# A change to a kernel

A Trainium2 kernel in raw Bass. Each change is traced through the code before it is run; then its result is given, and at the end why.

## The inputs

From the reference program:

~~~python
D_MODEL = 1024
BATCH = 1
SEQ = 256
DEPTH = 1
DEC_BATCH = 8
DEC_SEQ = 1
PAST_LEN = 2048
PAGE_SIZE = 128
POOL_WIDTH = 1024
POOL_WINDOWS = (2, 4, 8, 16)
POOL_GROUPS = len(POOL_WINDOWS)
POOL_GROUP_WIDTH = POOL_WIDTH // POOL_GROUPS
POOL_BUF = max(POOL_WINDOWS) - 1
RET_HEADS = 4
RET_QK_DIM = D_MODEL // RET_HEADS
RET_V_DIM = 2 * D_MODEL // RET_HEADS
RET_QK_WIDTH = RET_HEADS * RET_QK_DIM
RET_V_WIDTH = RET_HEADS * RET_V_DIM
RET_CHUNK = 128
ROPE_BASE = 10000.0
IN_SIZES = (POOL_WIDTH, RET_QK_WIDTH, RET_QK_WIDTH, RET_V_WIDTH, RET_V_WIDTH, D_MODEL, D_MODEL)
IN_WIDTH = sum(IN_SIZES)
IN_SPLITS = tuple(int(s) for s in np.cumsum(IN_SIZES)[:-1])
N_EXPERTS = 32
TOP_K = 4
D_EXPERT = D_MODEL
SWIGLU_LIMIT = 7.0
SWIGLU_ALPHA = 1.702
N_MOD = 6
EPS = 1e-6
kernel_name = "pool_retention_moe_adaln_decode_step"
_drawn_inputs = setup_inputs
def setup_inputs(seed: int = 0) -> dict:
    key = jax.random.key(seed)
    ks = jax.random.split(key, 24)
    f32 = jnp.float32
    D, E, F = D_MODEL, N_EXPERTS, D_EXPERT
    def nrm(k, shape, scale):
        return jax.random.normal(k, shape, f32) * scale
    return {
        "x_prompt": nrm(ks[0], (BATCH, SEQ, D), 1.0),
        "x_sample": nrm(ks[1], (DEC_BATCH, DEC_SEQ, D), 1.0),
        "c_prompt": nrm(ks[2], (BATCH, D), 1.0),
        "c_sample": nrm(ks[3], (DEC_BATCH, D), 1.0),
        "state_pool": nrm(ks[4], (DEPTH, DEC_BATCH, POOL_BUF, POOL_WIDTH), 1.0),
        "state_ret": nrm(ks[5], (DEPTH, DEC_BATCH, RET_HEADS, RET_QK_DIM, RET_V_DIM), 1.0),
        "w_ada": nrm(ks[6], (DEPTH, D, N_MOD * D), 0.5 * D ** -0.5),
        "b_ada": nrm(ks[7], (DEPTH, N_MOD * D), 0.02),
        "norm1_g": 1.0 + nrm(ks[8], (DEPTH, D), 0.1),
        "w_in": nrm(ks[9], (DEPTH, D, IN_WIDTH), D ** -0.5),
        "w_pool": nrm(ks[10], (DEPTH, POOL_GROUPS, POOL_GROUP_WIDTH, POOL_GROUP_WIDTH), POOL_GROUP_WIDTH ** -0.5),
        "pool_scale": 1.0 + nrm(ks[11], (DEPTH, POOL_WIDTH), 0.1),
        "w_up_pool": nrm(ks[12], (DEPTH, POOL_WIDTH, D), POOL_WIDTH ** -0.5),
        "w_up_ret": nrm(ks[13], (DEPTH, RET_V_WIDTH, D), RET_V_WIDTH ** -0.5),
        "w_out": nrm(ks[14], (DEPTH, D, D), D ** -0.5),
        "norm2_g": 1.0 + nrm(ks[15], (DEPTH, D), 0.1),
        "w_router": nrm(ks[16], (DEPTH, D, E), D ** -0.5),
        "b_router": nrm(ks[17], (DEPTH, E), 0.01),
        "w_expert_in": nrm(ks[18], (DEPTH, E, D, 2 * F), D ** -0.5),
        "b_expert_in": nrm(ks[19], (DEPTH, E, 2 * F), 0.01),
        "w_expert_out": nrm(ks[20], (DEPTH, E, F, D), F ** -0.5),
        "b_expert_out": nrm(ks[21], (DEPTH, E, D), 0.01),
        "final_norm_g": 1.0 + nrm(ks[22], (D,), 0.1),
    }
def setup_inputs(seed=0):
    import zlib
    import numpy as np
    out = dict(_drawn_inputs(seed))
    spreads = {}
    factors = {'pool_scale': 2.763, 'b_router': 7.716, 'b_expert_in': 29.991, 'b_expert_out': 36.611}
    for name, (base, spread) in spreads.items():
        noise = np.random.default_rng([zlib.crc32(name.encode()), seed]).standard_normal(out[name].shape)
        drawn = base * np.exp(spread * noise) if base else spread * noise
        out[name] = __import__('jax').numpy.asarray(drawn.astype(out[name].dtype))
    for name, factor in factors.items():
        out[name] = (out[name] * factor).astype(out[name].dtype)
    return out
~~~

## The kernel

This version passes the check below. Parts that the changes do not touch are left out, as marked.

~~~python
from contextlib import ExitStack
import numpy as np
import concourse.bass as bass
from concourse import mybir
F32 = mybir.dt.float32
F32R = mybir.dt.float32r
BF16 = mybir.dt.bfloat16
U32 = mybir.dt.uint32
I32 = mybir.dt.int32
ALU = mybir.AluOpType
ACT = mybir.ActivationFunctionType
AX = mybir.AxisListType.X
P = 128
D = 1024
KC = D // P
TP, TS = 256, 8
T = TP + TS
NB = 1 + TS
COL = 512
HEADS, QK, VD = 4, 256, 512
IN_W = 9 * D
NCH = IN_W // P
U0, Q0, K0, V0, G0, GA0, GB0 = 0, 8, 16, 24, 40, 56, 64
WINDOWS = (2, 4, 8, 16)
BUF = 15
E = 32
TOPK = 4
LIMIT, ALPHA, EPS = 7.0, 1.702, 1e-6
PAST = 2048
GROUP = 32
ADA_CHUNKS = 12
ADA_FIRST = 4
ADA_TURNED = (7, 4, 7)
IN_BLOCKS = IN_W // COL
IN_ORDER = (0, 1, 4, 5, 2, 3, 6, 7, 8, 9, 10, 11, 12, 13, 14, 15, 16, 17)
PLAIN = 10
STATES = 12
SPOTS = 4
V_TURNED = (4, 7, 5, 6)
RING = 3
PAD = 16
EXT = PAD + TP
POOL_GW = D // len(WINDOWS)
SKIP = 4096.0
SLOTS = 32
SIDES = P // SLOTS
QUARTER = D // SIDES
OVERS = 8
ITEMS = E + T * TOPK // SLOTS
SLOT_STEPS = 2
CHUNKS = 6
GAMMA = [float(np.exp(np.log(np.float32(1) - np.float32(2) ** np.float32(-5 - h)))) for h in range(HEADS)]
TILES = [(0, P), (P, P), (TP, TS)]
CONST = {}
# ... lines 55 to 61 left out
CONST_W = _at
EARLY_W = CONST["ones"][0] + P
def constant_table():
    t = np.zeros((P, CONST_W), np.float32)
    def put(name, a):
        a = np.asarray(a, np.float32).reshape(a.shape[0], -1)
        t[:a.shape[0], CONST[name][0]:CONST[name][0] + a.shape[1]] = a
# ... lines 69 to 81 left out
    put("eye8", np.tile(np.eye(TS).reshape(1, -1), (P, 1)))
    put("iota", np.tile(np.arange(P), (P, 1)))
    put("cntinv", np.tile(np.stack([1.0 / np.minimum(w, np.arange(TP) + 1) for w in WINDOWS]).reshape(1, -1), (P, 1)))
# ... lines 85 to 88 left out
    put("over", np.tile(SLOTS * np.arange(1, OVERS + 1), (P, 1)))
    put("slot", np.tile(np.arange(P) % SLOTS, (P, 1)))
    put("skip", np.full((P, 1), SKIP))
    put("eye96", np.tile(np.eye(E), (3, 1)))
    return t
def trunk_kernel(nc, x_prompt, x_sample, c_prompt, c_sample, state_pool, state_ret, w_ada, b_ada, norm1_g, w_in,
# ... lines 95 to 97 left out
    moe_rows = nc.dram_tensor("moe_rows", (T, D), F32, kind="Internal").ap()
    kept_rows = nc.dram_tensor("kept_rows", (2, NB, D), F32, kind="Internal").ap()
    ctx = ExitStack()
    with ctx:
        top = [(nc.sbuf_base + 63) // 64 * 64]
        def at(name, shape, offset, dt=F32):
            return nc.alloc_sbuf_tensor_at(name, shape, dt, offset=offset)
        def size(shape, dt=F32):
            return (int(np.prod(shape[1:])) * (2 if dt == BF16 else 4) + 31) // 32 * 32
        def new(name, shape, dt=F32):
            t = at(name, shape, top[0], dt)
            top[0] += size(shape, dt)
            return t
        dead_at = top[0] + 4 * CONST["ones"][0]
        ct = new("ct", [P, CONST_W])
        xT = new("xT", [P, KC, T])
# ... lines 114 to 205 left out
        x1_rows = new("x1_rows", [P, 3, D])
# ... lines 207 to 238 left out
        ps = ctx.enter_context(nc.psum_tensor("ps", [P, 8, 512], F32))
        def const(name, rows=P):
            a, w = CONST[name]
            return ct[0:rows, a:a + w]
        ident = const("ident")
        ones = const("ones")
        def over(ap, n):
            return ap.unsqueeze(1).broadcast_to([ap.shape[0], n, ap.shape[1]])
        def each(ap, n):
            return ap.unsqueeze(2).broadcast_to([ap.shape[0], ap.shape[1], n])
        def sem(name):
            return ctx.enter_context(nc.semaphore(name))
# ... lines 251 to 285 left out
        x1_turned, x1_copied = sem("x1_turned"), sem("x1_copied")
# ... lines 287 to 290 left out
        moe_cleared, out_bias_ready = sem("moe_cleared"), sem("out_bias_ready")
        xs_ready, xs_sample, xs_used = sem("xs_ready"), sem("xs_sample"), sem("xs_used")
        lt_ready, lt_turned, rstd3_ready = sem("lt_ready"), sem("lt_turned"), sem("rstd3_ready")
        rows_ready = sem("rows_ready")
# ... lines 295 to 300 left out
        hidden_taken, glu_ready, sig_ready, glu_step, act_ready = sem("hidden_taken"), sem("glu_ready"), sem("sig_ready"), sem("glu_step"), sem("act_ready")
# ... lines 302 to 313 left out
        def slot_of(i):
            return i % RING if i < shared else 2 - i % 2
        def nth_of(i):
            return sum(slot_of(m) == slot_of(i) for m in range(i + 1))
        slot_loads = [sum(slot_of(m) == s for m in range(len(order))) for s in range(RING)]
        def spot(i):
            half = slice(4 * (i % 2), 4 * (i % 2) + 4)
            return (vslot if i % SPOTS >= 2 else ring[0])[:, half, :]
        def ada_chunk(at_load, n):
            flat = ring[slot_of(at_load)][:].rearrange("p k n -> p (k n)")
            return flat.rearrange("p (k n) -> p k n", n=2 * D) if n < ADA_FIRST else flat
        def ada_source(n):
            if n < ADA_FIRST:
                return w_ada[0].rearrange("(k p) n -> p k n", p=P)[:, 2 * n:2 * n + 2, 0:2 * D]
            k = n - ADA_FIRST
            return w_ada[0, k * P:(k + 1) * P, 2 * D:6 * D]
        block = ctx.enter_context(nc.Block())
        @block.sync
        def _(sp):
            def columns(w, c):
                return w.rearrange("(k p) n -> p k n", p=P)[:, :, c * COL:(c + 1) * COL]
# ... lines 335 to 348 left out
            def fetch_state(i):
                b, hp = i // 2, i % 2
                if i >= SPOTS:
                    sp.wait_ge(st_stored[i % SPOTS], 16 * (i // SPOTS))
                    sp.wait_ge(so_done, (i - SPOTS) // 2 + 1)
                sp.dma_start(spot(i), state_ret[0, b, 2 * hp:2 * hp + 2].rearrange("h (c p) v -> p (h c) v", p=P)).then_inc(st_loaded[i % SPOTS], 16)
            def up(dst, ready, src, c):
                sp.dma_start(dst, columns(src, c)).then_inc(ready, 16)
# ... lines 357 to 397 left out
            def expert(e, j):
                if j < 4:
                    src = w_expert_in[0, e, 2 * P * j:2 * P * (j + 1)].rearrange("(p a) n -> p (a n)", a=2)
                else:
                    src = w_expert_out[0, e, COL * (j - 4):COL * (j - 3)].rearrange("(p a) n -> p (a n)", a=4)
                sp.dma_start(moe_ring[j][:].rearrange("p k n -> p (k n)"), src).then_inc(moe_loaded[j], 16)
# ... lines 404 to 419 left out
            for j in range(2):
                sp.wait_ge(chunk_used[j], items)
                sp.sem_inc(sp_pace, 1)
            sp.wait_ge(rows_free, items + 1)
            sp.sem_inc(sp_pace, 1)
            for t, (t0, n) in enumerate(TILES):
                sp.dma_start(y_in[t][0:n], moe_rows[t0:t0 + n]).then_inc(rows_in[t], 16)
            for t, (t0, n) in enumerate(TILES):
                sp.wait_ge(y_ready, t + 1)
# ... lines 429 to 437 left out
        def _(pe):
            def turn(out, in_):
                return nc.tensor.transpose(out, in_, ident[0:in_.shape[0], 0:in_.shape[0]])
            pe.wait_ge(const_in, 16)
# ... lines 442 to 452 left out
            pe.wait_ge(vec_in, 64)
            turn(ps[:, 6, 0:72], rows72[:]).then_inc(vec_turned, 1)
            def sum_squares(base):
                for k in range(KC):
                    pe.wait_ge(sq_ready, base + k + 1)
                    nc.tensor.matmul(ps[:, 6, 0:T], ones, sq[:, k % 2, :], start=(k == 0), stop=(k == KC - 1)).then_inc(sq_summed, 1)
            pe.wait_ge(c_copied, 1)
            def old_inputs_turned():
                pe.wait_ge(spool_in, 16)
                for g in range(2):
                    for k in range(4):
                        mm = turn(ps[:, 2 + g, k * 120:(k + 1) * 120], spool[:, (4 * g + k) * P:(4 * g + k + 1) * P])
                    mm.then_inc(pool_turned, 1)
# ... lines 466 to 482 left out
            def ada_columns(b):
                pe.wait_ge(ada_staged, b + 1)
                for j in range(4):
                    mm = turn(ps[:, ADA_TURNED[b], j * P:(j + 1) * P], mod_stage[b][:, j * P:(j + 1) * P])
                mm.then_inc(ada_turned, 1)
            def tails_turned():
                pe.wait_ge(pool_done, 1)
                for g in range(2):
                    for k in range(4):
                        mm = turn(ps[0:BUF + TS, 5 + g, k * P:(k + 1) * P], u_tail[:, 4 * g + k, :])
                    mm.then_inc(tail_turned, 1)
            def keys_turned():
                pe.wait_ge(rotated, 1)
                for g in range(4):
                    t, hp = g // 2, g % 2
                    if g == 0:
                        pe.wait_ge(mod_ready, 3)
                    elif g == 2:
                        pe.wait_ge(tail_copied, 2)
                    for k in range(4):
                        mm = turn(ps[:, V_TURNED[g], k * P:(k + 1) * P], projT[:, K0 + 4 * hp + k, t * P:(t + 1) * P])
                    mm.then_inc(k_turned, 1)
            def values_turned(first, end):
                for g in range(first, end):
                    c4, t = g // 3, g % 3
# ... lines 508 to 522 left out
            def scores(h):
                if h == 0:
                    pe.wait_ge(rotated, 2)
                    pe.wait_ge(v_copied, 6)
                else:
                    pe.wait_ge(score_taken, 2 * h)
                for t, cols, at0 in ((0, TP, 0), (1, P, TP)):
                    for c in range(2):
                        mm = nc.tensor.matmul(ps[:, 7, at0:at0 + cols], projT[:, K0 + 2 * h + c, t * P:(t + 1) * P],
                                              projT[:, Q0 + 2 * h + c, TP - cols:TP], start=(c == 0), stop=(c == 1))
                mm.then_inc(scored, 1)
            def retained(h, half):
                if half == 0:
                    pe.wait_ge(k_copied, 8)
                    pe.wait_ge(v_copied, 9 if h == 0 else 12)
                    pe.wait_ge(score_taken, 2 * (h + 1))
                for c in (2 * half, 2 * half + 1):
# ... lines 540 to 544 left out
                    nc.tensor.matmul(ps[:, 5 + n % 2, P:TP], vtok[:, 1, cols], scoresT[:, h % 2, TP:TP + P],
                                     start=False, stop=True, skip_group_check=True).then_inc(o_ready, 1)
                n = 2 * h + half
                if n >= 1:
# ... lines 549 to 552 left out
            def spread(n):
                b, h = n // HEADS, n % HEADS
                if n == 0:
                    pe.wait_ge(state_taken, 2 * HEADS)
                    pe.wait_ge(o_taken, 16)
                    pe.wait_ge(split_prepared, 2)
                    pe.wait_ge(values_split, 2)
                elif n >= 2:
                    pe.wait_ge(outer_ready, 2 * (n - 1))
                nc.tensor.matmul(ps[:, 4 + n % 2, :], sel_split[:, b * P:(b + 1) * P], v_split[:, h * VD:(h + 1) * VD],
                                 start=True, stop=True).then_inc(v_spread, 1)
            def state_rows(b):
                if b == 0:
                    pe.wait_ge(mask_ready, 1)
                    pe.wait_ge(score_taken, 2 * HEADS)
                pe.wait_ge(s_updated, HEADS * (b + 1))
                for c in range(2):
                    for h in range(HEADS):
                        mm = nc.tensor.matmul(ps[GROUP * h:GROUP * h + TS, 7, :], q_mask[:, 2 * h + c, b, :], spot(2 * b + h // 2)[:, 2 * (h % 2) + c, :],
                                              start=(b == 0 and c == 0), stop=(b == TS - 1 and c == 1))
                mm.then_inc(so_done, 1)
            def mixed(n):
                g, c = n // 2, n % 2
                if n == 0:
                    pe.wait_ge(mix_in, 16)
                    pe.wait_ge(pooled_s, 1)
                else:
                    pe.wait_ge(mix_taken, n)
                for k in range(2):
                    mm = nc.tensor.matmul(ps[:, 6, 0:T], w_mix[:, 2 * g + k, c * P:(c + 1) * P], projT[:, U0 + 2 * g + k, :], start=(k == 0), stop=(k == 1))
                mm.then_inc(mix_ready, 1)
            def rows_turned():
                pe.wait_ge(so_rows, 4)
                pe.wait_ge(mix_taken, KC)
                for c in range(16):
                    mm = turn(ps[:, 6, c * TS:(c + 1) * TS], o_rows[:, c * P:(c + 1) * P])
                mm.then_inc(so_turned, 1)
            def squares_summed(h):
                if h == 0:
                    pe.wait_ge(outer_ready, 2 * TS * HEADS)
                    pe.wait_ge(so_copied, 1)
                pe.wait_ge(o_squared, h + 1)
                for c in range(4):
                    mm = nc.tensor.matmul(ps[:, 4 + h, 0:T], ones, o_sq[h % 2][:, c, :], start=(c == 0), stop=(c == 3))
                mm.then_inc(o_summed, 1)
# ... lines 598 to 671 left out
            def shifts_routed():
                pe.wait_ge(route_in, 32)
                for k in range(KC):
                    mm = nc.tensor.matmul(ps[0:NB, 4, 0:E], modT[:, 24 + k, :], routew[:, k, :], start=(k == 0), stop=(k == KC - 1))
                mm.then_inc(shift_routed, 1)
            def shifts_spread():
                pe.wait_ge(sw_ready, 1)
                for t, (t0, n) in enumerate(TILES):
                    mm = nc.tensor.matmul(ps[0:n, 7, t * E:(t + 1) * E], const("selc", NB)[:, t0:t0 + n], sw[:], start=True, stop=True)
                mm.then_inc(spread_rows, 1)
            pe.wait_ge(gate_taken, 4 * (IN_BLOCKS - PLAIN))
            for j in range(2):
                a, b0, b1 = ((ring[0], vslot, ring[2]), (ring[1], ring[0], vslot))[j]
                for m in range(4):
# ... lines 686 to 706 left out
                    for k in range(KC):
                        mm = nc.tensor.matmul(ps[:, ba + 1, 0:T], b1[:, k, m * P:(m + 1) * P], projT[:, V0 + KC + k, :], start=False, stop=(k == KC - 1))
                    mm.then_inc(up_ready, 1)
                    if n == 1:
# ... lines 711 to 716 left out
            def scaled_turned(k):
                pe.wait_ge(xs_ready, k + 1)
                pe.wait_ge(xs_sample, k + 1)
                pe.wait_ge(sq_ready, KC + k + 1)
                nc.tensor.matmul(ps[0:E, 6, 0:T], routew[:, k, :], xs[:, k, :], start=(k == 0), stop=(k == KC - 1))
                nc.tensor.matmul(ps[E:2 * E, 6, 0:T], ones[:, 0:E], sq[:, k % 2, :], start=(k == 0), stop=(k == KC - 1)).then_inc(xs_used, 1)
                for t in range(2):
                    turn(ps[:, 2 * t + k // 4, (k % 4) * P:(k % 4 + 1) * P], xs[:, k, t * P:(t + 1) * P])
                if k == KC - 1:
                    pe.wait_ge(x1_ready, KC - 1)
                for c in {3: range(4), KC - 1: range(4, KC)}.get(k, ()):
                    turn(ps[0:TS, 7 if c < 4 else 4, (c % 4) * P:(c % 4 + 1) * P], xs[:, c, TP:T])
            for j in range(2):
                s = 2 - j
# ... lines 731 to 733 left out
                    if n >= 2:
                        pe.wait_ge(x1_ready, n - 1)
                    for k in range(KC):
                        mm = nc.tensor.matmul(ps[:, 4 + n % 2, 0:T], ring[s][:, k, m * P:(m + 1) * P], mergedT[:, k, :], start=(k == 0), stop=(k == KC - 1))
                    mm.then_inc(out_ready, 1)
                    if n >= 1:
                        scaled_turned(n - 1)
            scaled_turned(KC - 1)
            pe.wait_ge(lt_ready, 1)
            for t in range(3):
                mm = turn(ps[:, 5, t * 2 * E:(t + 1) * 2 * E], lt[:, t * P:(t + 1) * P])
            mm.then_inc(lt_turned, 1)
            pe.wait_ge(mask_sum, 1)
            for t in range(3):
                mm = nc.tensor.matmul(ps[0:E, 6, 3 * E:3 * E + 1], maskt[:, t, :], ones[:, 0:1], start=(t == 0), stop=(t == 2))
            mm.then_inc(counted, 1)
            for t in range(3):
                for k in range(t + 1):
                    mm = nc.tensor.matmul(ps[:, 5, t * E:(t + 1) * E], const("upper") if k == t else ones, maskt[:, k, :],
                                          start=(k == 0), stop=(k == t))
            mm.then_inc(ranked, 1)
            pe.wait_ge(items_summed, 1)
            for last, table in ((False, "upper"), (True, "ident")):
                nc.tensor.matmul(ps[:, 6, 0:E], item_nb[:], const(table, E)[:, 0:E], start=not last, stop=last)
            for last, table in ((False, "upper"), (True, "ident")):
                mm = nc.tensor.matmul(ps[0:E, 6, E:E + 1], const(table, E)[:, 0:E], item_nb[:, 0:1], start=not last, stop=last)
            mm.then_inc(counted, 1)
            pe.wait_ge(dues_ready, 1)
            nc.tensor.matmul(ps[:, 5, P:P + ITEMS + 1], ones[0:E], item_due[:], start=True, stop=True)
            nc.tensor.matmul(ps[:, 5, 2 * P:2 * P + ITEMS + 1], item_nb[:], item_due[:], start=True, stop=True).then_inc(dues_summed, 1)
            def rows_turned_back(first, end):
                for g in range(first, end):
                    t, half = g // 2, g % 2
                    t0, n = TILES[t]
                    if g >= 3:
                        pe.wait_ge(x1_copied, g - 2)
                    for k in range(4):
                        mm = turn(ps[0:n, (1, 6, 7)[g % 3], k * P:(k + 1) * P], xT[:, 4 * half + k, t0:t0 + n])
                    mm.then_inc(x1_turned, 1)
            def gather(q, first=False):
                pe.wait_ge(picked_ready, 3 * q + 3)
                for t, (t0, n) in enumerate(TILES):
                    if first:
                        pe.wait_ge(rows_ready, 2 * t + 2)
                    for g in range(SIDES):
                        mm = nc.tensor.matmul(side(6, g)[:, 0:QUARTER], picked[0:n, t, 0:SLOTS], rows[0:n, t, g * QUARTER:(g + 1) * QUARTER],
                                              start=(t == 0), stop=(t == 2))
                mm.then_inc(xg_ready, 1)
            def pick(q, e):
                pe.wait_ge(picked_ready, 3 * q + 3)
                for t in range(3):
                    values = slot_v[:, t, 0, :] if e is None else slot_v[:, t, bass.ds(e, 1), :].rearrange("p a b -> p (a b)")
                    mm = nc.tensor.matmul(ps[:, 5, 0:2], picked[:, t, :], values, start=(t == 0), stop=(t == 2))
                mm.then_inc(slots_ready, 1)
            def turn_gathered(q):
                pe.wait_ge(xg_taken, q + 1)
                for a in range(2):
                    mm = turn(ps[:, 3, a * P:(a + 1) * P], xg[:].rearrange("s (p a) -> s a p", a=2)[:, a, :])
                mm.then_inc(xg_turned, 1)
            def side(bank, g):
                return ps[SLOTS * g:SLOTS * (g + 1), bank, :]
            def biases(q):
                pe.wait_ge(bias_sel_ready, q + 1)
                pe.wait_ge(hidden_taken, 2 * q + 2)
                for g in range(SIDES):
                    nc.tensor.matmul(side(0, g), bias_sel[:], bsplit[:, g * COL:(g + 1) * COL], start=True, stop=False)
            def hidden(j, e):
                pe.wait_ge(moe_loaded[j], e * 16 + 16)
                w = moe_ring[j][:].rearrange("p k n -> p (k n)").rearrange("p (a n) -> p a n", a=2)
                for a in range(2):
                    for g in range(SIDES):
                        mm = nc.tensor.matmul(side(0, g), xgT[:, a, j * SLOTS:(j + 1) * SLOTS], w[:, a, g * COL:(g + 1) * COL],
                                              start=False, stop=(j == 3 and a == 1))
                mm.then_inc(chunk_used[j], 1)
            def turn_hidden(q):
                pe.wait_ge(act_ready, q + 1)
                pe.sem_inc(pe_pace, 1)
                for a in range(4):
                    mm = turn(ps[:, 4, 2 * SLOTS * a:2 * SLOTS * (a + 1)], act[:].rearrange("s (p a) -> s a p", a=4)[:, a, :])
                mm.then_inc(act_turned, 1)
            def outward(q, e, final=False):
                pe.wait_ge(out_bias_ready, q + 1)
                pe.wait_ge(eo_taken, q + 1)
                for g in range(SIDES):
                    nc.tensor.matmul(side(2, g)[:, 0:QUARTER], bias_out[:], bsplit_out[:, g * QUARTER:(g + 1) * QUARTER], start=True, stop=False)
                pe.wait_ge(act_taken, q + 1)
                for h in range(2):
                    if final and h == 1:
                        rows_turned_back(3, 6)
                    pe.wait_ge(moe_loaded[4 + h], e * 16 + 16)
                    w = moe_ring[4 + h][:].rearrange("p k n -> p (k n)").rearrange("p (a n) -> p a n", a=4)
                    for a in range(4):
                        for g in range(SIDES):
                            mm = nc.tensor.matmul(side(2, g)[:, 0:QUARTER], actT[:, a, h * SLOTS:(h + 1) * SLOTS], w[:, a, g * QUARTER:(g + 1) * QUARTER],
                                                  start=False, stop=(h == 1 and a == 3))
                    mm.then_inc(chunk_used[4 + h], 1)
            gather(0, True)
            biases(0)
            turn_gathered(0)
            pe.wait_ge(xgT_ready, 1)
            hidden(0, 0)
            pe.wait_ge(routes_ready, 1)
            pick(0, None)
            hidden(1, 0)
            items = pe.value_load(cum_i[0:1, E - 1:E], min_val=E, max_val=ITEMS)
            second = pe.value_load(item_i[0:1, 1:2], min_val=0, max_val=E - 1)
            pe.wait_ge(slots_taken, SLOT_STEPS)
            pick(1, second)
            gather(1)
            hidden(2, 0)
            hidden(3, 0)
            turn_gathered(1)
            with pe.Fori(1, items) as q:
                before = pe.value_load(item_i[0:1, bass.ds(q - 1, 1)], min_val=0, max_val=E - 1)
                e = pe.value_load(item_i[0:1, bass.ds(q, 1)], min_val=0, max_val=E - 1)
                after = pe.value_load(item_i[0:1, bass.ds(q + 1, 1)], min_val=0, max_val=E - 1)
                biases(q)
                pe.wait_ge(xgT_ready, q + 1)
                hidden(0, e)
                turn_hidden(q - 1)
                hidden(1, e)
                outward(q - 1, before)
                gather(q + 1)
                hidden(2, e)
                hidden(3, e)
                turn_gathered(q + 1)
                pe.wait_ge(slots_taken, SLOT_STEPS * q + SLOT_STEPS)
                pick(q + 1, after)
            last = pe.value_load(item_i[0:1, bass.ds(items - 1, 1)], min_val=0, max_val=E - 1)
            rows_turned_back(0, 3)
            turn_hidden(items - 1)
            outward(items - 1, last, True)
            pe.wait_ge(x1_copied, 6)
            for h in range(2):
                nc.tensor.matmul(ps[:, h, :], const("selc", NB)[:, 0:P], gate_rows[:, h * COL:(h + 1) * COL], start=True, stop=True)
            for h in range(2):
                mm = nc.tensor.matmul(ps[0:TS, 6 + h, :], const("selc", NB)[:, TP:T], gate_rows[:, h * COL:(h + 1) * COL], start=True, stop=True)
            mm.then_inc(gates_spread, 1)
        @block.scalar
        def _(act_e):
            def load(dst, src, ready):
                act_e.dma_start(dst, src).then_inc(ready, 16)
            load(ct[:, 0:EARLY_W], consts[:, 0:EARLY_W], const_in)
            load(rows72[0:48], b_ada[0].rearrange("(a p) -> a p", p=P), vec_in)
# ... lines 878 to 883 left out
            for k in range(KC):
                act_e.wait_ge(x_turned, k + 1)
                nc.scalar.copy(xT[:, k, :], ps[:, k % 4, 0:T]).then_inc(x_copied, 1)
            def squares(base):
                for k in range(KC):
                    if k >= 2:
                        act_e.wait_ge(sq_summed, base + k - 1)
                    nc.scalar.activation(sq[:, k % 2, :], xT[:, k, :], ACT.Square).then_inc(sq_ready, 1)
                act_e.wait_ge(var_ready, 1)
                nc.scalar.activation(rstd[:], rstd[:], ACT.Sqrt).then_inc(std_ready, 1)
            def modulate(h, scale, shift0, count):
                act_e.wait_ge(normed, count)
                for k in range(KC):
                    nc.scalar.activation(h[:, k, 0:TP], h[:, k, 0:TP], ACT.Identity, bias=modT[:, shift0 + k, 0:1],
                                         scale=scale[:, k, 0:1]).then_inc(h_ready, 1)
# ... lines 899 to 906 left out
            def take_keys():
                act_e.wait_ge(late_const, 16)
                for g in range(4):
                    t, hp = g // 2, g % 2
                    act_e.wait_ge(k_turned, g + 1)
                    for h in (2 * hp, 2 * hp + 1):
                        nc.scalar.activation(kdec[:, t, h * QK:(h + 1) * QK], ps[:, V_TURNED[g], (h % 2) * QK:(h % 2 + 1) * QK], ACT.Copy,
                                             scale=const("kdecay")[:, t * HEADS + h:t * HEADS + h + 1]).then_inc(k_copied, 1)
            def take_values(first, end):
                for g in range(first, end):
                    c4, t = g // 3, g % 3
                    n = TILES[t][1]
                    bank = V_TURNED[g % 4] if g < 9 else (5, 6, 4)[g - 9]
                    act_e.wait_ge(v_turned, g + 1)
                    nc.scalar.copy(vtok[0:n, t, c4 * COL:(c4 + 1) * COL], ps[0:n, bank, :]).then_inc(v_copied, 1)
            def take_retained(first):
                for n in (first, first + 1):
                    act_e.wait_ge(o_ready, n + 1)
                    nc.scalar.copy(projT[:, V0 + n, 0:TP], ps[:, 5 + n % 2, 0:TP]).then_inc(o_taken, 1)
            def make_outer(n):
                h, b = n % HEADS, n // HEADS
                act_e.wait_ge(v_spread, n + 1)
                if n >= 2:
                    act_e.wait_ge(s_updated, n - 1)
                for c in range(2):
                    nc.scalar.activation(outer[:, n % 2, c, :], ps[:, 4 + n % 2, :], ACT.Copy,
                                         scale=projT[:, K0 + 2 * h + c, TP + b:TP + b + 1]).then_inc(outer_ready, 1)
            def take_mixed(n):
                act_e.wait_ge(mix_ready, n + 1)
                if n == 0:
                    act_e.wait_ge(mask_ready, 1)
                nc.scalar.activation(projT[:, Q0 + n, :], ps[:, 6, 0:T], ACT.Copy, scale=vecT[:, 64 + n:65 + n]).then_inc(mix_taken, 1)
            def square_heads(first):
                act_e.wait_ge(so_copied, 1)
                for h in (first, first + 1):
                    if h >= 2:
                        act_e.wait_ge(o_summed, h - 1)
                    nc.scalar.activation(o_sq[h % 2][:], projT[:, V0 + 4 * h:V0 + 4 * h + 4, :], ACT.Square).then_inc(o_squared, 1)
            for p in range(IN_BLOCKS):
# ... lines 946 to 953 left out
                for j in range(4):
                    if p < PLAIN and j % 2 == 0:
                        act_e.wait_ge(in_ready, 4 * p + j + 1)
                        nc.scalar.copy(projT[:, first + j, :], ps[:, j, 0:T]).then_inc(even_taken, 1)
                    elif p >= PLAIN:
                        act_e.wait_ge(in_ready, 4 * p + j + 1)
                        nc.scalar.activation(projT[:, first + j, :], ps[:, j, 0:T], ACT.Silu if p < PLAIN + 4 else ACT.Sigmoid).then_inc(gate_taken, 1)
                    if (p, j) == (8, 2):
                        take_keys()
# ... lines 963 to 985 left out
                        square_heads(2)
                    elif (p, j) == (17, 0):
                        act_e.wait_ge(var_ready, 2)
                        nc.scalar.activation(o_rs[:], o_rs[:], ACT.Sqrt).then_inc(std_ready, 1)
            for k in range(KC):
                act_e.wait_ge(x1_ready, k + 1)
                if k >= 2:
                    act_e.wait_ge(xs_used, k - 1)
                nc.scalar.activation(xs[:, k, 0:TP], xT[:, k, 0:TP], ACT.Copy, scale=scale2[:, k, 0:1]).then_inc(xs_ready, 1)
                nc.scalar.activation(sq[:, k % 2, :], xT[:, k, :], ACT.Square).then_inc(sq_ready, 1)
            act_e.wait_ge(var_ready, 3)
            nc.scalar.activation(rstd3[:], rstd3[:], ACT.Sqrt).then_inc(std_ready, 1)
            act_e.wait_ge(exp_in, 1)
            nc.scalar.activation(wk[:], wk[:], ACT.Exp).then_inc(exp_out, 1)
            act_e.sem_inc(eo_taken, 1)
            def take_gathered(q):
                act_e.wait_ge(xg_turned, q + 1)
                nc.scalar.copy(xgT[:].rearrange("p a s -> p (a s)"), ps[:, 3, 0:2 * P]).then_inc(xgT_ready, 1)
            def squash(q):
                act_e.wait_ge(chunk_used[3], q + 1)
                nc.scalar.copy(lin[:], ps[2 * SLOTS:P, 0, :]).then_inc(lin_ready, 1)
                act_e.wait_ge(lin_ready, q + 1)
                act_e.sem_inc(hidden_taken, 1)
                take_gathered(q + 1)
                act_e.wait_ge(glu_ready, q + 1)
                nc.scalar.activation(glu_s[:], glu_g[:], ACT.Sigmoid, scale=ALPHA).then_inc(sig_ready, 1)
            def take_hidden(q):
                act_e.wait_ge(act_turned, q + 1)
                nc.scalar.copy(actT[:].rearrange("p a s -> p (a s)"), ps[:, 4, 0:8 * SLOTS]).then_inc(act_taken, 1)
            def take_outward(q):
                act_e.wait_ge(chunk_used[5], q + 1)
                act_e.wait_ge(rows_free, q + 1)
                act_e.wait_ge(slots_taken, SLOT_STEPS * q + SLOT_STEPS)
                for g in range(SIDES):
                    side = slice(SLOTS * g, SLOTS * (g + 1))
                    mv = nc.scalar.activation(ostage[:, g * QUARTER:(g + 1) * QUARTER], ps[side, 2, 0:QUARTER], ACT.Copy, scale=slots_w[side, bass.ds(q, 1)])
                mv.then_inc(eo_taken, 1)
            take_gathered(0)
            def take_rows(first, end):
                for g in range(first, end):
                    t, half = g // 2, g % 2
                    n = TILES[t][1]
                    act_e.wait_ge(x1_turned, g + 1)
                    nc.scalar.copy(x1_rows[0:n, t, half * COL:(half + 1) * COL], ps[0:n, (1, 6, 7)[g % 3], :]).then_inc(x1_copied, 1)
            act_e.wait_ge(moe_cleared, 32)
            act_e.wait_ge(routes_ready, 1)
            items = act_e.value_load(cum_i[0:1, E - 1:E], min_val=E, max_val=ITEMS)
            squash(0)
            with act_e.Fori(1, items) as q:
                take_hidden(q - 1)
                take_outward(q - 1)
                squash(q)
            take_rows(0, 3)
            take_hidden(items - 1)
            take_rows(3, 6)
            take_outward(items - 1)
            def square_rows(t):
                n = TILES[t][1]
                act_e.wait_ge(y_added, t + 1)
                nc.scalar.activation(y_sq[t][0:n], y_out[t][0:n], ACT.Square, accum_out=small[0:n, 2 + t:3 + t]).then_inc(y_squared, 1)
            def take_root(t):
                act_e.wait_ge(var_ready, 4 + t)
                nc.scalar.activation(small[:, 5 + t:6 + t], small[:, 5 + t:6 + t], ACT.Sqrt).then_inc(std_ready, 1)
            act_e.wait_ge(std_ready, 3)
            nc.scalar.activation(rstd3[:], rstd3[:], ACT.Sqrt).then_inc(std_ready, 1)
            square_rows(0)
            square_rows(1)
# ... lines 1053 to 1057 left out
        def _(dve):
            done = [0]
            def step(ins):
                done[0] += 1
                ins.then_inc(dve_step, 1)
                dve.wait_ge(dve_step, done[0])
# ... lines 1064 to 1069 left out
            def norm(h, base):
                dve.wait_ge(sq_summed, base + KC)
                ts(rstd[:], ps[:, 6, 0:T], 1.0 / D, EPS, ALU.mult, ALU.add).then_inc(var_ready, 1)
                dve.wait_ge(std_ready, 1)
                step(nc.vector.reciprocal(rstd[:], rstd[:]))
                step(tt(h[:], xT[:], over(rstd[:], KC), ALU.mult))
            def modulate_samples(h, scale, shift0):
                step(tt(h[:, :, TP:T], h[:, :, TP:T], scale[:, :, 1:NB], ALU.mult))
                tt(h[:, :, TP:T], h[:, :, TP:T], modT[:, shift0:shift0 + KC, 1:NB], ALU.add).then_inc(samples_ready, 1)
# ... lines 1079 to 1081 left out
            def stage_rows(b, ready):
                dve.wait_ge(ada_ready, ready)
                if b == 0:
                    cp(mod_stage[b][:], ps[:, 4 + b, :]).then_inc(ada_staged, 1)
                else:
                    dve.wait_ge(rows_biased, 16 * 8)
                    tt(mod_stage[b][:], ps[:, 4 + b, :], b_rows[b - 1][:], ALU.add).then_inc(ada_staged, 1)
            def take_columns(b):
                dve.wait_ge(ada_turned, b + 1)
                mod = modT[:, 16 * b:16 * b + 16, :].rearrange("p (g j) n -> p g j n", j=4)
                turned = ps[:, ADA_TURNED[b], :].rearrange("p (j g n) -> p g j n", j=4, g=4)[:, :, :, 0:NB]
                if b == 0:
                    tt(mod, turned, vecT[:, 0:16].rearrange("p (g j) -> p g j", j=4).unsqueeze(3).broadcast_to([P, 4, 4, NB]), ALU.add).then_inc(mod_ready, 1)
                else:
                    cp(mod, turned).then_inc(mod_ready, 1)
# ... lines 1097 to 1102 left out
            def take_block(p, j):
                dve.wait_ge(in_ready, 4 * p + j + 1)
                cp(projT[:, 4 * IN_ORDER[p] + j, :], ps[:, j, 0:T]).then_inc(odd_taken, 1)
            def rotate(first, scale):
                v = projT[:, first:first + KC, :].rearrange("p (h c) t -> p h c t", c=2)
                x1, x2 = v[:, :, 0, :], v[:, :, 1, :]
# ... lines 1109 to 1155 left out
            for g in range(2):
                dve.wait_ge(tail_turned, g + 1)
                cp(u_rows[:, g * COL:(g + 1) * COL], ps[0:BUF + TS, 5 + g, :]).then_inc(tail_copied, 1)
            take_block(8, 3)
            take_block(9, 1)
            def take_scores(h):
                dve.wait_ge(scored, h + 1)
                if h >= 2:
                    dve.wait_ge(o_ready, 4 * (h - 1))
                dec = const("decay")[:, h * TP:(h + 1) * TP]
                tt(scoresT[:, h % 2, 0:TP], ps[:, 7, 0:TP], dec, ALU.mult).then_inc(score_taken, 1)
                tt(scoresT[:, h % 2, TP:TP + P], ps[:, 7, TP:TP + P], dec[:, 0:P], ALU.mult).then_inc(score_taken, 1)
            def take_state(n):
                dve.wait_ge(state_ready, n + 1)
                if n >= 2:
                    dve.wait_ge(state_stored[n % 2], 16 * (n // 2))
                cp(s_stage[:, n % 2, :], ps[:, 4, :]).then_inc(state_taken, 1)
            def split_high(i):
                rest, high = vtok[0:TS, 2, i * D:(i + 1) * D], v_split[0:TS, i * D:(i + 1) * D]
                if i == 0:
                    dve.wait_ge(split_prepared, 2)
                    dve.wait_ge(v_copied, 12)
                step(cp(high, rest))
                step(tt(rest, rest, high, ALU.subtract))
                step(cp(v_half[:], rest))
            def split_low(i):
                rest, cols = vtok[0:TS, 2, i * D:(i + 1) * D], slice(i * D, (i + 1) * D)
                step(cp(v_split[GROUP:GROUP + TS, cols], v_half[:]))
                step(tt(rest, rest, v_half[:], ALU.subtract))
                step(cp(v_split[2 * GROUP:2 * GROUP + TS, cols], rest))
                dve.sem_inc(values_split, 1)
# ... lines 1187 to 1243 left out
            for n in range(KC):
# ... lines 1245 to 1248 left out
                step(stt(xT[:, n, 0:TP], ps[:, 4 + n % 2, 0:TP], modT[:, 16 + n, 0:1], xT[:, n, 0:TP], ALU.mult, ALU.add))
                tt(xT[:, n, TP:T], xT[:, n, TP:T], up_a[:, 0:TS], ALU.add).then_inc(x1_ready, 1)
                dve.wait_ge(x1_ready, n + 1)
                tt(xs[:, n, TP:T], xT[:, n, TP:T], scale2[:, n, 1:NB], ALU.mult).then_inc(xs_sample, 1)
            dve.wait_ge(xs_used, KC)
            cp(lt[:, 0:T], ps[0:2 * E, 6, 0:T]).then_inc(lt_ready, 1)
# ... lines 1255 to 1274 left out
            def scale_rows(t):
                n = TILES[t][1]
                for h in range(2):
                    bank = 2 * t + h if t < 2 else (7, 4)[h]
                    cols = slice(h * COL, (h + 1) * COL)
                    shift = sh_rows[:, cols] if t < 2 else sh_sample[:, cols]
                    stt(rows[0:n, t, cols], ps[0:n, bank, :], rstd3[0:n, t:t + 1], shift, ALU.mult, ALU.add).then_inc(rows_ready, 1)
            scale_rows(0)
            dve.wait_ge(counted, 1)
# ... lines 1284 to 1317 left out
            def choose(q, e):
                for t in range(3):
                    ts(picked[:, t, :], const("slot"), item_base[:, bass.ds(q, 1)], rankm[:, t, bass.ds(e, 1)], ALU.add, ALU.is_equal).then_inc(picked_ready, 1)
            def take_slots(q, at_q):
                dve.wait_ge(slots_ready, q + 1)
                ts(slots_u[:, at_q], ps[:, 5, 0:1], const("skip"), None, ALU.add).then_inc(slots_taken, 1)
                cp(slots_w[:, at_q], ps[:, 5, 1:2]).then_inc(slots_taken, 1)
            def take_gathered(q):
                dve.wait_ge(xg_ready, q + 1)
                cp(xg[:], ps[:, 6, 0:QUARTER]).then_inc(xg_taken, 1)
# ... lines 1328 to 1345 left out
            for j in range(2, CHUNKS):
                dve.wait_ge(chunk_used[j], items)
            step(nc.vector.memset(small[:, 2:5], 0.0))
            dve.wait_ge(gates_spread, 1)
            def add_rows(t):
                n = TILES[t][1]
                bank = 0 if t < 2 else 6
                gates = ps[0:n, bank:bank + 2, :].rearrange("p b n -> p (b n)")
                dve.wait_ge(rows_in[t], 16)
                step(tt(y_out[t][0:n], y_in[t][0:n], gates, ALU.mult))
                tt(y_out[t][0:n], y_out[t][0:n], x1_rows[0:n, t, :], ALU.add).then_inc(y_added, 1)
            def variance(t):
                dve.wait_ge(y_squared, t + 1)
                ts(small[:, 5 + t:6 + t], small[:, 2 + t:3 + t], 1.0 / D, EPS, ALU.mult, ALU.add).then_inc(var_ready, 1)
            def finish_rows(t):
                n = TILES[t][1]
                dve.wait_ge(std_ready, 5 + t)
                step(nc.vector.reciprocal(small[:, 5 + t:6 + t], small[:, 5 + t:6 + t]))
                stt(y_out[t][0:n], y_out[t][0:n], small[0:n, 5 + t:6 + t], g_final[0:n], ALU.mult, ALU.mult).then_inc(y_ready, 1)
# ... lines 1365 to 1375 left out
        def _(pool):
            done = [0]
            def step(ins):
                done[0] += 1
                ins.then_inc(pool_step, 1)
                pool.wait_ge(pool_step, done[0])
# ... lines 1382 to 1384 left out
            for g in range(8):
                pool.dma_start(b_rows[g // 4][GROUP * (g % 4):GROUP * (g % 4 + 1)],
                               b_ada[:, 2 * D + g * COL:2 * D + (g + 1) * COL].broadcast_to([GROUP, COL])).then_inc(rows_biased, 16)
            pool.wait_ge(pool_turned, 2)
            step(nc.gpsimd.memset(ext[:, :, 0:PAD], 0.0))
# ... lines 1390 to 1409 left out
            for g in range(4):
                kind, half = g // 2, g % 2
                pool.dma_start(kept_rows[kind, :, half * COL:(half + 1) * COL], mod_stage[1 + kind][GROUP * (2 + half):GROUP * (2 + half) + NB]).then_inc(rows_kept, 16)
            pool.wait_ge(tail_stored, 48)
            pool.wait_ge(pooled_s, 1)
# ... lines 1415 to 1447 left out
            for i in range(2):
                pool.dma_start(moe_rows.rearrange("t n -> (t n)").rearrange("(p i n) -> p i n", p=96, i=2)[:, i, :], b_full[:, 0:11 * P]).then_inc(moe_cleared, 16)
            pool.wait_ge(moe_cleared, 32)
            pool.sem_inc(rows_free, 1)
            pool.wait_ge(mask_sum, 1)
            first = const("eye96", 96)[:, 0:1].broadcast_to([96, SLOTS])
            cp(bias_sel[:], first).then_inc(bias_sel_ready, 1)
            cp(bias_out[:], first).then_inc(out_bias_ready, 1)
            pool.wait_ge(routes_ready, 1)
            pool.dma_start(g_final[:], final_norm_g.unsqueeze(0).broadcast_to([P, D])).then_inc(late_in, 16)
            items = pool.value_load(cum_i[0:1, E - 1:E], min_val=E, max_val=ITEMS)
            def bias_column(dst, e, ready):
                column = const("eye96", 96)[:, bass.ds(e, 1)]
                cp(dst[:], column.broadcast_to([96, SLOTS])).then_inc(ready, 1)
            def scatter(q, here):
# ... lines 1463 to 1469 left out
                pool.indirect_dma_start(out=moe_rows, out_offset=bass.IndirectOffsetOnAxis(ap=slot_u[0:SLOTS, 0:1], axis=0),
                                        in_=ostage[:], in_offset=None,
                                        bounds_check=T - 1, oob_is_err=False, compute_op=ALU.add).then_inc(eo_stored, 16)
                pool.wait_ge(eo_stored, q * 16 + 16)
                pool.sem_inc(rows_free, 1)
# ... lines 1475 to 1486 left out
_INS = ["x_prompt", "x_sample", "c_prompt", "c_sample", "state_pool", "state_ret", "w_ada", "b_ada", "norm1_g", "w_in",
        "w_pool", "pool_scale", "w_up_pool", "w_up_ret", "w_out", "norm2_g", "w_router", "b_router", "w_expert_in",
        "b_expert_in", "w_expert_out", "b_expert_out", "final_norm_g"]
_OUTS = [(1, TP, D), (TS, 1, D), (1, 1, BUF, D), (1, 1, HEADS, QK, VD), (1, TS, BUF, D), (1, TS, HEADS, QK, VD)]
def kernel(**inputs):
# ... lines 1492 to 1497 left out
    for name, a in [(n, inputs[n]) for n in _INS] + [("consts", constant_table())]:
        a = _np.ascontiguousarray(a)
        arrays[f"in_{name}_dram"] = a
        args.append(nc.dram_tensor(f"in_{name}_dram", a.shape, _mybir.dt.from_np(a.dtype), kind="ExternalInput").ap())
    for i, shape in enumerate(_OUTS):
        args.append(nc.dram_tensor(f"out_{i}_dram", shape, F32, kind="ExternalOutput").ap())
# ... lines 1504 to 1507 left out
~~~

## The check

Each version is built for the chip and then run in the instruction-level simulator with its race detector on. The run must end, and the outputs must be finite and agree with the reference within bounds. A version can fail by a data race, a semaphore race, a deadlock, NaN or inf, wrong values, a read of memory that it has not written, or a refusal by the build. The simulator fills memory that was never written with NaN and refuses most reads of bytes that still belong to an earlier tile. The race detector takes semaphore waits and drains, with what follows from them, as order. Queue order serves between TensorE's matmuls and transposes, except in the row-tile case below; on another engine it does not order a compute instruction's write after an earlier compute instruction's read, whatever the distance. It also counts as data races, when nothing orders them, two engines on one PSUM bank and 32-partition quadrant, reads included; two matmuls from different row tiles of one tiling mode into one bank and quadrant; and two Pool instructions in which different Q7 cores both read or both write the same 16 partitions, the cores being counted from each operand's start partition. A wait on an engine's compute instruction covers its earlier compute instructions. Most reads of SBUF or PSUM bytes last written under another tensor's name are refused, padding included.

## Change 1, to the kernel above

~~~diff
--- before.py
+++ after.py
@@ -743,6 +743,17 @@
             for t in range(3):
                 mm = turn(ps[:, 5, t * 2 * E:(t + 1) * 2 * E], lt[:, t * P:(t + 1) * P])
             mm.then_inc(lt_turned, 1)
+            def rows_turned_back(first, end):
+                for g in range(first, end):
+                    t, half = g // 2, g % 2
+                    t0, n = TILES[t]
+                    if g >= 1:
+                        pe.wait_ge(x1_copied, g)
+                    for k in range(4):
+                        mm = turn(ps[0:n, 6 if g < 3 else 0, k * P:(k + 1) * P], xT[:, 4 * half + k, t0:t0 + n])
+                    mm.then_inc(x1_turned, 1)
+            rows_turned_back(0, 3)
+            pe.wait_ge(x1_copied, 3)
             pe.wait_ge(mask_sum, 1)
             for t in range(3):
                 mm = nc.tensor.matmul(ps[0:E, 6, 3 * E:3 * E + 1], maskt[:, t, :], ones[:, 0:1], start=(t == 0), stop=(t == 2))
@@ -758,18 +769,11 @@
             for last, table in ((False, "upper"), (True, "ident")):
                 mm = nc.tensor.matmul(ps[0:E, 6, E:E + 1], const(table, E)[:, 0:E], item_nb[:, 0:1], start=not last, stop=last)
             mm.then_inc(counted, 1)
+            pe.wait_ge(rows_ready, 2)
+            rows_turned_back(3, 6)
             pe.wait_ge(dues_ready, 1)
             nc.tensor.matmul(ps[:, 5, P:P + ITEMS + 1], ones[0:E], item_due[:], start=True, stop=True)
             nc.tensor.matmul(ps[:, 5, 2 * P:2 * P + ITEMS + 1], item_nb[:], item_due[:], start=True, stop=True).then_inc(dues_summed, 1)
-            def rows_turned_back(first, end):
-                for g in range(first, end):
-                    t, half = g // 2, g % 2
-                    t0, n = TILES[t]
-                    if g >= 3:
-                        pe.wait_ge(x1_copied, g - 2)
-                    for k in range(4):
-                        mm = turn(ps[0:n, (1, 6, 7)[g % 3], k * P:(k + 1) * P], xT[:, 4 * half + k, t0:t0 + n])
-                    mm.then_inc(x1_turned, 1)
             def gather(q, first=False):
                 pe.wait_ge(picked_ready, 3 * q + 3)
                 for t, (t0, n) in enumerate(TILES):
@@ -811,15 +815,13 @@
                 for a in range(4):
                     mm = turn(ps[:, 4, 2 * SLOTS * a:2 * SLOTS * (a + 1)], act[:].rearrange("s (p a) -> s a p", a=4)[:, a, :])
                 mm.then_inc(act_turned, 1)
-            def outward(q, e, final=False):
+            def outward(q, e):
                 pe.wait_ge(out_bias_ready, q + 1)
                 pe.wait_ge(eo_taken, q + 1)
                 for g in range(SIDES):
                     nc.tensor.matmul(side(2, g)[:, 0:QUARTER], bias_out[:], bsplit_out[:, g * QUARTER:(g + 1) * QUARTER], start=True, stop=False)
                 pe.wait_ge(act_taken, q + 1)
                 for h in range(2):
-                    if final and h == 1:
-                        rows_turned_back(3, 6)
                     pe.wait_ge(moe_loaded[4 + h], e * 16 + 16)
                     w = moe_ring[4 + h][:].rearrange("p k n -> p (k n)").rearrange("p (a n) -> p a n", a=4)
                     for a in range(4):
@@ -860,9 +862,8 @@
                 pe.wait_ge(slots_taken, SLOT_STEPS * q + SLOT_STEPS)
                 pick(q + 1, after)
             last = pe.value_load(item_i[0:1, bass.ds(items - 1, 1)], min_val=0, max_val=E - 1)
-            rows_turned_back(0, 3)
             turn_hidden(items - 1)
-            outward(items - 1, last, True)
+            outward(items - 1, last)
             pe.wait_ge(x1_copied, 6)
             for h in range(2):
                 nc.tensor.matmul(ps[:, h, :], const("selc", NB)[:, 0:P], gate_rows[:, h * COL:(h + 1) * COL], start=True, stop=True)
@@ -995,8 +996,17 @@
                 nc.scalar.activation(sq[:, k % 2, :], xT[:, k, :], ACT.Square).then_inc(sq_ready, 1)
             act_e.wait_ge(var_ready, 3)
             nc.scalar.activation(rstd3[:], rstd3[:], ACT.Sqrt).then_inc(std_ready, 1)
+            def take_rows(first, end):
+                for g in range(first, end):
+                    t, half = g // 2, g % 2
+                    n = TILES[t][1]
+                    act_e.wait_ge(x1_turned, g + 1)
+                    nc.scalar.copy(x1_rows[0:n, t, half * COL:(half + 1) * COL], ps[0:n, 6 if g < 3 else 0, :]).then_inc(x1_copied, 1)
+            act_e.wait_ge(moe_cleared, 32)
+            take_rows(0, 3)
             act_e.wait_ge(exp_in, 1)
             nc.scalar.activation(wk[:], wk[:], ACT.Exp).then_inc(exp_out, 1)
+            take_rows(3, 6)
             act_e.sem_inc(eo_taken, 1)
             def take_gathered(q):
                 act_e.wait_ge(xg_turned, q + 1)
@@ -1021,13 +1031,6 @@
                     mv = nc.scalar.activation(ostage[:, g * QUARTER:(g + 1) * QUARTER], ps[side, 2, 0:QUARTER], ACT.Copy, scale=slots_w[side, bass.ds(q, 1)])
                 mv.then_inc(eo_taken, 1)
             take_gathered(0)
-            def take_rows(first, end):
-                for g in range(first, end):
-                    t, half = g // 2, g % 2
-                    n = TILES[t][1]
-                    act_e.wait_ge(x1_turned, g + 1)
-                    nc.scalar.copy(x1_rows[0:n, t, half * COL:(half + 1) * COL], ps[0:n, (1, 6, 7)[g % 3], :]).then_inc(x1_copied, 1)
-            act_e.wait_ge(moe_cleared, 32)
             act_e.wait_ge(routes_ready, 1)
             items = act_e.value_load(cum_i[0:1, E - 1:E], min_val=E, max_val=ITEMS)
             squash(0)
@@ -1035,9 +1038,7 @@
                 take_hidden(q - 1)
                 take_outward(q - 1)
                 squash(q)
-            take_rows(0, 3)
             take_hidden(items - 1)
-            take_rows(3, 6)
             take_outward(items - 1)
             def square_rows(t):
                 n = TILES[t][1]
~~~

### Trace

1. The hunks, in order.
- PE, after `lt_turned`: `rows_turned_back` is redefined with bank 6 for g<3, bank 0 for g≥3 and the wait `x1_copied ≥ g`. It is called for (0,3), followed by `pe.wait_ge(x1_copied, 3)`.
- PE, after the second `counted`: `wait_ge(rows_ready, 2)` and `rows_turned_back(3, 6)` are added; the old definition (banks 1, 6, 7) is removed.
- PE `outward`: the `final` argument and its call are removed.
- PE tail: `rows_turned_back(0, 3)` is removed; `wait_ge(x1_copied, 6)` stays.
- ACT, after the `rstd3` Sqrt: `take_rows` moves here with banks 6/0; `wait_ge(moe_cleared, 32)` moves up; `take_rows(0,3)` comes before Exp and `take_rows(3,6)` after it.
- ACT: the old definition, the old wait and the two old calls are removed.

2. Bank 6, first PE write (g=0: `ps[0:128, 6, 0:512]`). Previous users are the `scaled_turned` matmuls into `ps[0:2E, 6, 0:T]` and the DVE read `cp(lt[:, 0:T], ps[0:2 * E, 6, 0:T]).then_inc(lt_ready, 1)`. Can the transposes overwrite before DVE has read? `pe.wait_ge(lt_ready, 1)` stands above them, so the read is complete. Earlier ACT reads of bank 6 (`take_mixed`) precede the `scaled_turned` writes and are unchanged.

3. The loop g=0..2. g=0: tile 0, xT chunks 0..3, `x1_turned`=1, ACT copies, `x1_copied`=1. g=1 waits `x1_copied ≥ 1`: tile 0, chunks 4..7. g=2 waits ≥2: tile 1, chunks 0..3. Each overwrite follows the completed copy, because the increment sits on the copy itself. After g=2, `wait_ge(x1_copied, 3)` holds the count matmul into `ps[0:E, 6, 96:97]` until the third copy is done. That matmul has `start=(t == 0)`, so the bits left by the transposes are cleared. DVE's read after `counted ≥ 1` therefore also follows ACT's last read of bank 6.

4. Does DVE touch bank 6 while ACT reads it? The printed DVE work in this stretch is the `lt` copy (before) and `scale_rows(0)` on banks 0 and 1. The routing lines 1255 to 1274 are left out; by PE's printed writes they take `lt_turned` from bank 5. No printed line puts a second engine on bank 6.

5. Source xT. DVE writes `xT[:, n, 0:TP]` and `xT[:, n, TP:T]`, incrementing `x1_ready`, then waits on it and increments `xs_sample`. `scaled_turned(7)` holds `pe.wait_ge(xs_sample, 8)`, which covers all eight chunks. Reading xT earlier than before only shortens its needed life.

6. Bank 0, g=3. It holds the xs transposes `ps[:, 2 * t + k // 4, ...]` for t=0, k<4, read by `scale_rows(0)` at h=0 (bank 0) and h=1 (bank 1), with `rows_ready` reaching 1 and 2. `scale_rows(0)` is printed before `dve.wait_ge(counted, 1)`. Are these the first two increments? `gather` waits `rows_ready ≥ 2 * t + 2` per tile t in the passing code, which fits the order 0, 1, 2. All increments come from one DVE queue, so the value 2 names definite instructions. The wait closes the overwrite. Tiles 1 and 2 use banks 2, 3, 7, 4 and do not meet bank 0.

7. The loop g=3..5 on bank 0. g=3 waits `x1_copied ≥ 3` (met): tile 1, chunks 4..7. g=4 waits ≥4: t=2, n=8, `ps[0:8, 0, ...]`, source `xT[:, 0..3, 256:264]`, with identity 128×128. g=5 waits ≥5. ACT reads `ps[0:8, 0, :]`, exactly the rows written.

8. The next writer of bank 0 is `biases(0)`: `matmul(side(0, g), ...)`, partitions 0..31 for g=0, the quadrant that ACT's copy g=5 reads. Before the change ACT did not read bank 0 ahead of it. What orders copy 5 before this write? PE's printed waits between are `dues_ready ≥ 1`, `picked_ready ≥ 3`, `rows_ready` 2/4/6, `bias_sel_ready ≥ 1` and `hidden_taken ≥ 2`. `x1_copied ≥ 6` is waited only at the tail.

9. Each of those waits, tested for a path through ACT after copy 5.
- `bias_sel_ready`: Pool increments it after `mask_sum ≥ 1`, which PE itself awaited before g=3. No ACT completion after copy 5 is involved.
- `picked_ready`, `rows_ready`, `dues_ready`: DVE. DVE's links to ACT here are `std_ready` and `exp_out`, and Exp is issued before `take_rows(3, 6)`, so it covers copies 0..2 only. `dues_summed` comes from PE and follows copy 4.
- `hidden_taken ≥ 2` at q=0: ACT's only printed increment is in `squash(q)`, after `chunk_used[3] ≥ q + 1`. That needs `hidden(3, 0)`, which comes after `biases(0)`. So the first two counts are not ACT's; they must be initial increments from another engine, in lines left out. At q=1 the value 4 is those two, plus ACT's one, plus one more.
- `eo_taken`: `act_e.sem_inc(eo_taken, 1)` follows `take_rows(3, 6)`, but PE waits on it only in `outward`, later than `biases(0)`. It is also a bare increment, and the Trainium skill, PSUM — Partial Sum Buffer, states that a sequencer increment is no completion signal.

No ACT compute instruction after copy 5 completes before `xgT_ready`, and `take_gathered(0)` needs `turn_gathered(0)`, which PE issues after `biases(0)`. The unseen DVE and Pool lines have no ACT semaphore past copy 5 to wait on except `x1_copied` and `eo_taken`; in the old order `x1_copied` rose only after the loop, so they cannot wait on it here. The PE write of bank 0, quadrant 0, and ACT's read of `ps[0:8, 0, :]` are unordered, on the same bytes.

10. Deadlock? ACT reaches `take_rows(0,3)` after `var_ready ≥ 3` (DVE, after `lt_turned`) and `moe_cleared ≥ 32` (Pool DMAs, ahead of Pool's `mask_sum` wait). PE's wait for `x1_copied ≥ 3` delays `counted`, and ACT's copies need nothing from `counted`. The earlier Pool waits in lines 1415 to 1447 are left out. For g≥3, PE needs ACT past `exp_in ≥ 1`. If DVE raised `exp_in` only after `dues_summed`, a cycle would form; that line is not printed, and no printed line shows a cycle.

11. x1_rows lifetime. It now is written before the expert loop and read in `add_rows`. It is allocated by `new("x1_rows", [P, 3, D])`; lines 114 to 238, which would show any overlap with other buffers, are left out. The moved `moe_cleared` wait orders the writes after the DMAs that read `b_full`. ACT's `square_rows` and DVE's reads follow `gates_spread`, behind `x1_copied ≥ 6`.

12. Removed blocks. The old waits `x1_copied ≥ g - 2` guarded banks 1, 6, 7 at the tail, which ACT no longer reads. The tail matmuls into banks 0, 1, 6, 7 follow `outward(items - 1)`, with its waits on `act_taken` and `eo_taken` and `turn_hidden`'s on `act_ready`, as before.

13. Weighing. Steps 2 to 7 close. Steps 10 and 11 show no fault in printed lines. Step 9 finds an unordered pair met on every run: ACT's copy g=5 out of bank 0 against the first matmul of `biases(0)`. The detector goes by waits, not timing, so the version is expected to fail there as a data race on PSUM bank 0.

Verdict before the run: it fails with a data race (chance of passing: 10 in 100).

### Result

The version failed with a data race.

~~~text
PsumBankConflict: PSUM bank conflict (core 0): PE WRITE(ps) and the earlier Activation READ(ps) both use PSUM bank 0, partitions 0-31, and nothing orders them: the earlier instruction is Activation instruction #229 and engine PE is only synchronized with Activation instructions through #228.
Prior Instruction I-3519 : ACT TensorCopy wait:S[x1_turned]>=6 out=[dt.float32@x1_rows_128_set+2560:[[3072, 8], [1, 512]]] in=[dt.float32@ps_set:[[4096, 8], [1, 512]]]  update:S[x1_copied]++1
Current Instruction I-2706 :  PE Matmult wait:S[hidden_taken]>=2 out=[dt.float32@ps_set:[[4096, 32], [1, 512]]] in=[dt.bfloat16@bsplit_100_set:[[2048, 96], [1, 512]], dt.bfloat16@bias_sel_137_set:[[32, 96], [1, 32]]] start_tensor_calc=True stop_tensor_calc=False tile_size=(128, 32) tile_position=(0, 0) 
~~~

## Trying a fix

Steps 8 and 9 found this. Activation #229, the `x1_turned` ≥ 6 copy, is g=5; PE, covered through #228, is at the `hidden_taken` ≥ 2 matmul of `biases(0)`. A wait for `x1_copied` ≥ 6 must precede it; bank 6 already has its closing wait.

~~~diff
--- before.py
+++ after.py
@@ -831,4 +831,5 @@
                     mm.then_inc(chunk_used[4 + h], 1)
             gather(0, True)
+            pe.wait_ge(x1_copied, 6)
             biases(0)
             turn_gathered(0)
~~~

The sixth count of `x1_copied` sits on copy g=5, so the first bank 0 write of `biases(0)` now follows that read. Copy 5 needs only the transposes PE has already issued, and g=4 already made PE wait past Exp, so no new cycle arises. The remaining risk is the earlier write of `x1_rows`, whose neighbours in memory are not printed, and later code that the first fault hid. Chance of passing: 82 in 100.

The patched version passed the check.

The run confirms that `pe.wait_ge(x1_copied, 6)` closes the conflict on bank 0 and that the moved copies then pass the whole check; it was not run on a chip. The patch cures the fault, since it waits for the increment on the last copy itself. It keeps the whole change and gives up only the overlap of that copy with `biases(0)` and the PE work behind it.

## Why change 1 failed

The deciding rule stands in the check: two engines on one PSUM bank and quadrant need an order, reads included. Before the change, ACT's row copies used banks 1, 6 and 7 after the loop, and `gather`'s `rows_ready` waits covered DVE's read of bank 0.

A chip is exposed too (not run): the Trainium skill, PSUM — Partial Sum Buffer, states that an overlapping TensorE write and ScalarE read raise a collision error with wrong read data, and a late copy would take bias values into `x1_rows`.

The trace in hindsight. The forecast was right, and steps 8 and 9 decided it. One sentence of step 8 is false as written: ACT did read bank 0 ahead of `biases(0)` before the change, in `ps[:, k % 4, 0:T]` and `ps[:, j, 0:T]`. The later of those reads, of the gates, are covered by `pe.wait_ge(gate_taken, 4 * (IN_BLOCKS - PLAIN))`, and that wait covers ACT's earlier instructions with them, so the step's conclusion stands. In step 10, "For g≥3" is one too early: g=3 waits only for `x1_copied` ≥ 3, which ACT reaches before Exp, and PE needs ACT past `exp_in` from g=4 on. Step 9's reading of the first two `hidden_taken` counts rested on left-out lines; the message confirms that they bring no order with the last copy. Steps 4, 6, 10 and 11 also leaned on left-out lines (DVE routing, the order of `scale_rows`, `exp_in`, the `x1_rows` layout). The patched version keeps all of that code and adds one wait, so in the simulator the deadlock doubt of step 10 and the overlap doubt of step 11 are settled as no fault.

To carry over. When a transpose-and-copy loop moves onto a PSUM bank, its in-loop wait covers every copy except the last. Find the next access by another engine to that bank and quadrant, and check that some wait orders it after the last copy: a wait for the final count of the copy's own semaphore, or for anything that can happen only after that copy has completed.
